# A change to a kernel

A Trainium2 kernel in raw Bass. Each change is traced through the code before it is run; then its result is given, and at the end why.

## The inputs

From the reference program:

~~~python
D_MODEL = 1024
BATCH = 1
SEQ = 512
DEPTH = 2
GRID_W = 64
CTX_LEN = 256
N_EVEN = (DEPTH + 1) // 2
N_ODD = DEPTH // 2
EPS = 1e-6
ROPE_THETA = 10000.0
CONV_K = 5
Q_BLOCK = 128
DN_HEADS = 8
DN_DK = 128
DN_DV = 128
DN_CHUNK = 64
SSD_HEADS = 16
SSD_HEAD_DIM = 64
SSD_GROUPS = 2
SSD_STATE = 128
SSD_CHUNK = 128
SSD_INNER = SSD_HEADS * SSD_HEAD_DIM
DA_HEADS = 8
DA_DIM = 64
MLA_HEADS = 8
MLA_Q_RANK = 512
MLA_KV_RANK = 256
MLA_NOPE = 128
MLA_ROPE = 64
MLA_V = 128
FFN_HIDDEN = ((8 * D_MODEL + 3 * 256 - 1) // (3 * 256)) * 256
DN_QK = DN_HEADS * DN_DK
DN_VW = DN_HEADS * DN_DV
SSD_BC = SSD_GROUPS * SSD_STATE
EV_CONV = 2 * DN_QK + DN_VW + SSD_INNER + 2 * SSD_BC
EV_GATE = DN_VW + SSD_INNER
EV_SMALL = 4 * DN_HEADS + 2 * SSD_HEADS
EV_IN = EV_CONV + EV_GATE + EV_SMALL
EV_CONV_SPLITS = [DN_QK, 2 * DN_QK, 2 * DN_QK + DN_VW, 2 * DN_QK + DN_VW + SSD_INNER, 2 * DN_QK + DN_VW + SSD_INNER + SSD_BC]
EV_MIX = DN_VW + SSD_INNER
DA_QK = DA_HEADS * 2 * DA_DIM
~~~

The reference program's inputs, by name, type and shape:

~~~text
x: float32 [1, 512, 1024]
c: float32 [1, 1024]
ctx: float32 [1, 256, 1024]
c_ctx: float32 [1024]
ada_w: float32 [2, 1024, 6144]
ada_b: float32 [2, 6144]
norm_mix: float32 [2, 1024]
norm_ffn: float32 [2, 1024]
ffn_w_in: float32 [2, 1024, 5632]
ffn_w_out: float32 [2, 2816, 1024]
ev_w_in: float32 [1, 1024, 6720]
ev_conv_w: float32 [1, 5, 4608]
ev_conv_b: float32 [1, 4608]
dn_a_log: float32 [1, 2, 8]
dn_dt_bias: float32 [1, 2, 8]
dn_norm: float32 [1, 128]
ssd_a_log: float32 [1, 2, 16]
ssd_dt_bias: float32 [1, 2, 16]
ssd_d: float32 [1, 16]
ssd_norm: float32 [1, 1024]
ev_w_out: float32 [1, 2048, 1024]
od_w_in: float32 [1, 1024, 3904]
da_q_norm: float32 [1, 64]
da_k_norm: float32 [1, 64]
da_lambda: float32 [1, 4, 64]
da_sub_norm: float32 [1, 128]
mla_q_a_norm: float32 [1, 512]
mla_w_uq: float32 [1, 512, 1536]
mla_kv_a_norm: float32 [1, 256]
mla_w_ukv: float32 [1, 256, 2048]
mla_q_norm: float32 [1, 192]
mla_k_norm: float32 [1, 192]
od_w_out: float32 [1, 2048, 1024]
~~~

## The kernel

This version passes the check below. Parts that the changes do not touch are left out, as marked.

~~~python
import math
from contextlib import ExitStack
import numpy as np
import concourse.bass as bass
from concourse import mybir
P = 128
D = 1024
KD = D // P
LAT = 512
CTX = 256
T = LAT + CTX
HALF = T // 2
NT = T // P
# ... lines 14 to 33 left out
C_UF = 128
C_UB = 256
C_IND = 384
C_BLK = 416
C_LATER = 672
C_EARLIER = 800
# ... lines 40 to 42 left out
C_ALL = C_SIN + LAT
# ... lines 44 to 75 left out
def constants():
# ... lines 77 to 80 left out
    out[:, C_UF:C_UF + P] = lower
    out[:, C_UB:C_UB + P] = upper
# ... lines 83 to 126 left out
ADDED = {r: [(k, parts) for k, parts in SQUARED[r] if 0 < k < KD - 1] for r in (1, 2, 3)}
ADDED0 = {r: sum(len(ADDED[x]) for x in range(1, r)) for r in (1, 2, 3)}
SPLIT0 = {r: sum(KD - WHOLE[x] for x in range(1, r)) for r in (1, 2, 3)}
# ... lines 130 to 136 stand in the diff
          "ss_su": ("rec_su", 20), "ss_ssum": ("dn_ss", 2), "sd_turn": ("dn_x6", 12), "sd_bc": ("dn_y5", 12), "sd_tok": ("dn_kv", 24),
          "sd_gf": ("dn_gg", 10), "sd_e": ("dn_e", 12), "sd_rhs": ("dn_rhs", 24), "sd_rha": ("dn_sq", 4),
          "ss_sq": ("dn_orec", 12), "ss_ln": ("dn_oln", 12), "ss_root": ("dn_og", 12), "sd_high": ("dn_y6", 12),
# ... lines 140 to 182 left out
    S = schedule()
# ... lines 184 to 227 left out
def build(nc, a, out, scr):
# ... lines 229 to 231 left out
    S = schedule()
    whole = ExitStack()
    table = {}
    def sig(name):
        name = SHARED[name][0] if name in SHARED else name
        if name not in table:
            table[name] = whole.enter_context(nc.semaphore(name))
        return table[name]
    def past(name):
        return SHARED[name][1] if name in SHARED else 0
    def tile(stack, name, shape, dt=f32):
        return stack.enter_context(nc.sbuf_tensor(name, [P] + shape, dt))
    with whole:
        cst = tile(whole, "cst", [C_ALL])
# ... lines 246 to 258 left out
        gcol = gone[:, 0:30 * 48].rearrange("p (x t n) -> p x t n", x=5, t=NT)
# ... lines 260 to 262 left out
        ps = whole.enter_context(nc.psum_tensor("ps", [P, 8, 512], f32))
        ident = cst[:, C_ID:C_ID + P]
# ... lines 265 to 267 left out
        blk = cst[:, C_BLK:C_BLK + P]
        cos, sin = cst[:, C_COS:C_COS + LAT], cst[:, C_SIN:C_SIN + LAT]
        tri = (cst[:, C_UF:C_UF + P], cst[:, C_UB:C_UB + P])
        diag = cst[:, C_DIAG:C_DIAG + P]
        strict = (cst[:, C_LATER:C_LATER + P], cst[:, C_EARLIER:C_EARLIER + P])
# ... lines 273 to 365 left out
            dout = ktok[:, :, :].rearrange("p c n -> p (c n)").rearrange("p (h t) -> p h t", h=4)
            oacc = dv[:, :, :].rearrange("p h t -> p (h t)").rearrange("p (c h n) -> p c h n", c=NT, h=4)
            R6 = dv[:, :, :].rearrange("p h t -> p (h t)")[:, 0:24 * 64].rearrange("p (s n) -> p s n", n=64)
# ... lines 369 to 380 stand in the diff
        srsb = place("srs", 144, [2, P])
        srs = [srsb[:, j, :] for j in range(2)]
        ecs = [place(f"ecs{j}", 44 + 2 * j, [512]) for j in range(2)]
        cbd = place("cbd", 14, [P + NT * 32])
        cbf, dte = cbd[:, 0:P], cbd[:, P:P + NT * 32].rearrange("p (t n) -> p t n", t=NT)
        grows, heads_of = place("grows", 32, [T], f32r), place("heads_of", 72, [32 * 64], f32r)
        MhL, MhC = place("MhL", 32, [16, LAT], f32r), place("MhC", 80, [16, CTX], f32r)
        MlL, MlC = place("MlL", 64, [8, LAT], f32r), place("MlC", 96, [8, CTX], f32r)
        G0h, G0l = place("G0h", 80, [4, T], f32r), place("G0l", 92, [4, T], f32r)
        Tb = [tuple(place(f"T{n}{j}", 104 + 12 * j + 6 * x, [4, HALF], f32r) for x, n in enumerate("hl")) for j in range(3)]
        sg, hd, adl = place("sg", 140, [T]), place("hd", 143, [T]), place("adl", 146, [2, D])
        first_sum, gate_sum, up_sum = place("first_sum", 154, [HALF])[:, :], gone[:, 0:HALF], gone[:, HALF:T]
        junk = place("junk", 140, [D])[:, :]
        weight_sums = {1: place("sum1", 30, [512])[:, :], 3: place("sum3", 14, [512])[:, :], 6: gone[:, T:T + 512]}
        spare = [place(f"spare{j}", kb, [2, HALF])[:, :, :] for j, kb in enumerate((86, 89, 98, 101))]
# ... lines 396 to 398 left out
        das, dak, mkh, mkl, mqh, mql, mrs = ([place(f"{n}{j}", at + (b0, b1)[j], shape, f32r) for j in range(2)] for n, at, b0, b1, shape in (
            ("das", 0, 64, 81, [2, LAT]), ("dak", 8, 64, 81, [2, T]), ("mkh", 0, 2, 95, [T]), ("mkl", 3, 2, 95, [T]),
            ("mqh", 0, 10, 101, [LAT]), ("mql", 2, 10, 101, [LAT]), ("mrs", 4, 10, 101, [LAT])))
        krh, krl = place("krh", 26, [T], f32r), place("krl", 29, [T], f32r)
        av, mv = [place("av0", 18, [T]), place("av1", 138, [T])], [place("mv0", 21, [T]), place("mv1", 78, [T])]
        prb = [place(f"prb{j}", 120 + 6 * j, [2, T]) for j in range(3)]
        pT = [place(f"pT{j}", 109 + 2 * j, [4, P]) for j in range(4)]
        stats = place("stat", 146, [24])
# ... lines 407 to 426 left out
        def load_slab(sp, n, i):
            w = width(n, i)
            sp.wait_ge(sig("slab_lo"), 2 * i + n + 1)
            for x in range(2):
                h = slice(x * w // 2, (x + 1) * w // 2)
# ... lines 432 to 445 left out
        def hi_slab(act, n, i, before=None):
# ... lines 447 to 459 left out
        def product(pe, pair, use, lhs, rhs, k, w, m=P, order=None, ready=None, cols=None, done="gemm_done", span=None):
            if use is not None:
                pe.wait_ge(sig(f"gemm_evac{pair}"), use + 1)
            for s, c in enumerate(order or range(k)):
# ... lines 464 to 467 left out
                for b, at, t0, t1 in cols or (EVEN if w == T else ((0, 0, 0, w),)):
                    o = ps[0:m, 2 * pair + b, at:at + t1 - t0]
# ... lines 470 to 560 left out
        def pe_fo(pe, grp, first, n):
            n0, ns, u0, c0 = S[f"fo0{grp}"]
            def chunk(k, **more):
                slot, at = (n0 + k // 2) % 2, (k % 2) * P
# ... lines 565 to 576 left out
        def pe_fo_split(pe):
            n0, ns, u0, c0 = S["fo05"]
            first, n = sum(GROUPS[0][:5]), GROUPS[0][5]
            def chunk(k, j, **more):
# ... lines 581 to 587 left out
                at = (k % 2) * P
# ... lines 589 to 650 left out
        def pe_setup(pe):
# ... lines 652 to 670 left out
            for b in range(ADA_FIRST + 3):
                if b < ADA_FIRST:
                    pe_ada_rows(pe, b % 2, b, 16 * (b // 2) + 16)
                if 1 <= b <= ADA_FIRST:
                    if b == 1:
                        pe.wait_ge(sig("rstd_ln"), 1)
# ... lines 677 to 713 left out
        def pe_deltanet(pe, g):
# ... lines 715 to 753 left out
            pe.wait_ge(sig("dn_w"), past("dn_w") + 3 * g + 2)
# ... lines 755 to 773 left out
            def far(q, c):
# ... lines 775 to 777 left out
                for h in range(4):
                    for d in range(2):
                        near, away = slice(64 * d, 64 * d + 64), slice(64 - 64 * d, 128 - 64 * d)
# ... lines 781 to 783 left out
            def corner(q, c):
# ... lines 785 to 788 left out
                for h in range(4):
                    for d in range(2):
                        near, away = slice(64 * d, 64 * d + 64), slice(64 - 64 * d, 128 - 64 * d)
# ... lines 792 to 794 left out
            pe.wait_ge(sig("dn_w"), past("dn_w") + 3 * g + 3)
# ... lines 796 to 819 left out
            for k in range(NT):
                cs = [ORDER[d][k] for d in range(2)]
                if k:
                    for bank, src, name in ((0, dk, "rec_ks"), (2, dq, "rec_qs")):
                        for d in range(2):
                            tc = slice(cs[d] * P, (cs[d] + 1) * P)
# ... lines 826 to 887 left out
        def scol(j, c, d, g, h0=0, n=8):
            at = 16 + 16 * d + 8 * g + h0
            return gcol[:, j, c, at:at + n]
        def pe_ssd(pe):
# ... lines 892 to 898 stand in the diff
                done = sum(len(x) for slot, x in SFIN.items() if slot + 1 < n - 2)
                if done:
                    pe.wait_ge(sig("ss_ln"), past("ss_ln") + done)
# ... lines 902 to 906 left out
                g, c = SITEMS[n]
                pe.wait_ge(sig("sd_tok"), past("sd_tok") + 2 * n + 1)
                nc.tensor.transpose(ps[:, 0, 0:P], sB[g][:, c * P:(c + 1) * P], ident).then_inc(sig("sd_tr"), 1)
# ... lines 910 to 922 stand in the diff
                pe.wait_ge(sig("sd_m"), past("sd_m") + 2 * n + 2)
                pe.wait_ge(sig("sd_tok"), past("sd_tok") + 2 * n + 2)
                if n:
                    pe.wait_ge(sig("sd_yi"), past("sd_yi") + n)
                for h in range(8):
                    half = slice(64 * (h % 2), 64 * (h % 2) + 64)
                    ins = nc.tensor.matmul(ps[half, 4, (h // 2) * P:(h // 2 + 1) * P], xtok[:, g, c, h * 64:(h + 1) * 64],
                                           GM[n % 3][:, h, :], start=True, stop=True, tile_position=(0, 64 * (h % 2)))
                ins.then_inc(sig("sd_y"), 1)
            def read(slot, d):
# ... lines 933 to 936 left out
                tc = slice(c * P, (c + 1) * P)
# ... lines 938 to 945 left out
            def spread(slot, d):
# ... lines 947 to 950 left out
                tc = slice(c * P, (c + 1) * P)
# ... lines 952 to 956 left out
                for j in range(4):
                    at = 16 * g + 8 * d + 2 * j
                    ins = nc.tensor.matmul(ps[:, 6, j * P:(j + 1) * P], heads_of[0:64, 64 * at:64 * at + P],
# ... lines 960 to 987 left out
            for c in range(NT):
                for x in range(2):
                    ins = nc.tensor.matmul(ps[32 * x:32 * x + 32, 5 + c // 4, (c % 4) * P:(c % 4) * P + P], gcol[:, 2, c, 16:48], ident,
                                           start=True, stop=True, tile_position=(0, 32 * x))
# ... lines 992 to 1039 left out
        def latent(t, k):
            at = LAT * min(k, 4) + T * max(k - 4, 0)
            return t[:, at:at + (LAT if k < 4 else T)]
# ... lines 1043 to 1118 left out
        def pe_attention(pe):
            def scores(i, n):
                kind, hh, x = ITEMS[n % 12]
                if x == 0:
                    name, count = (f"da_in{hh}", 64) if kind == "da" else (f"ml_in{hh}", 96)
                    pe.wait_ge(sig(name), past(name) + count * (i + n // 12) + count)
                    if kind == "ml":
                        pe.wait_ge(sig("kr_in"), past("kr_in") + 64)
# ... lines 1127 to 1227 left out
        def pe_seven(pe, grp):
            n0, ns, u0, c0 = S[f"fi0{grp}"]
            for s in range(ns):
                x = 4 * (grp - 1) + s
                for q, bank in enumerate(SEVEN):
# ... lines 1233 to 1244 left out
                    if x == 0 and q in (1, 2, 3, 5):
                        pe.wait_ge(sig("t_lo"), past("t_lo") + (8 if q == 5 else 6))
                    h, l, o = piece(Wh, q), piece(Wl, q), ps[:, bank, 0:HALF]
                    for k in range(4):
                        at = slice(P * k, P * k + P)
# ... lines 1250 to 1298 left out
        def act_sums(act, r, w, wides, ready=None, weights=None):
# ... lines 1300 to 1313 left out
            nc.scalar.activation(rstd[:, 0:w], banks(6, 2, w), ACT.Ln, scale=1.0 / D, bias=epsc[:, 0:1]).then_inc(sig("rstd_ln"), 1)
            act.wait_ge(sig("rstd_ln"), r + 1)
            nc.scalar.activation(rstd[:, 0:w], rstd[:, 0:w], ACT.Exp, scale=-0.5).then_inc(sig("rstd_done"), 1)
# ... lines 1317 to 1338 left out
        def act_root(act, r, x):
            t0, t1 = HALVES[r][x]
            act.wait_ge(sig("nq_ss"), 2 * (r - 1) + x + 1)
            nc.scalar.activation(nrs[:, t0:t1], ps[:, 6 + x, 0:t1 - t0], ACT.Ln, scale=1.0 / D, bias=epsc[:, 0:1]).then_inc(sig("nq_ln"), 1)
            act.wait_ge(sig("nq_ln"), 2 * (r - 1) + x + 1)
            nc.scalar.activation(nrs[:, t0:t1], nrs[:, t0:t1], ACT.Exp, scale=-0.5).then_inc(sig("nq_rs"), 1)
# ... lines 1345 to 1413 left out
        def act_in0(act, gates):
# ... lines 1415 to 1427 left out
            def silu_out(i, jj, cc):
# ... lines 1429 to 1434 left out
                act.dma_start(scr_p[:, ds(m, 1), 0:512], obuf[cc][:, 0:512].unsqueeze(1)).then_inc(sig(f"store{cc}"), 16)
                act.dma_start(scr_p[:, ds(m, 1), 512:T], obuf[cc][:, 514:770].unsqueeze(1)).then_inc(sig(f"store{cc}"), 16)
# ... lines 1437 to 1452 left out
            act.wait_ge(sig("edges"), 6)
# ... lines 1454 to 1456 left out
            def gate_body(i, last, taken=False):
                for jj in range(2):
                    if not (last and jj == 1) and not (taken and jj == 0):
                        hi_slab(act, n0 + 18 + jj + 1, i, before=4 * i + c0 + 36 + 2 * jj)
                    for cc in range(2):
                        if last and jj == 1 and cc == 1:
                            act.wait_ge(sig("cum_ready"), 6)
                            for j in (2, 3, 4):
                                nc.scalar.activation(gcol[:, j, :, :], gcol[:, j, :, :], ACT.Exp).then_inc(sig("cum_exp"), 1)
# ... lines 1466 to 1471 left out
                        act.dma_start(scr_p[:, ds(m, 1), 0:512], obuf[cc][:, 0:512].unsqueeze(1)).then_inc(sig(f"store{cc}"), 16)
                        act.dma_start(scr_p[:, ds(m, 1), 512:T], obuf[cc][:, 512:T].unsqueeze(1)).then_inc(sig(f"store{cc}"), 16)
            gate_body(0, False, True)
            loop(act, 4, gate_body, 1)
        def act_deltanet(act, g):
# ... lines 1477 to 1495 left out
            def scaled_values(c):
                for h in range(4):
                    ins = nc.scalar.activation(vtok[:, c, h * P:(h + 1) * P], ps[:, 7, h * P:(h + 1) * P], ACT.Copy,
                                               scale=kcol[:, 4 * c + h:4 * c + h + 1])
# ... lines 1500 to 1502 left out
            act.wait_ge(sig("dn_z"), past("dn_z") + 4 * g + 2)
# ... lines 1504 to 1508 left out
            nc.scalar.activation(kcol[:, :], kcol[:, :], ACT.Exp, scale=0.5).then_inc(sig("dn_kr"), 1)
# ... lines 1510 to 1523 left out
            act.wait_ge(sig("dn_w"), past("dn_w") + 3 * g + 3)
            for q in range(NT):
                act.wait_ge(sig("dn_x5"), 6 * g + q + 1)
                nc.scalar.activation(X5[q][:, :, :].rearrange("p h n -> p (h n)"), ps[:, q, 0:128], ACT.Copy, scale=-1.0)\
                    .then_inc(sig("dn_xe5"), 1)
            def far_taken(q):
# ... lines 1530 to 1532 left out
                nc.scalar.activation(X6[q % 2][:, :, :].rearrange("p h n -> p (h n)"), ps[:, q % 2, 0:256], ACT.Copy, scale=-1.0)\
                    .then_inc(sig("dn_xe6"), 1)
            def corner_taken(q, c):
                act.wait_ge(sig("dn_y6"), 6 * g + q + 1)
                for d in range(2):
                    near, away = slice(64 * d, 64 * d + 64), slice(64 - 64 * d, 128 - 64 * d)
# ... lines 1539 to 1541 left out
            act.wait_ge(sig("dn_z"), past("dn_z") + 4 * g + 4)
# ... lines 1543 to 1562 left out
            def rooted(f):
                c = FINAL[f][0]
                if f < 2:
                    act.wait_ge(sig("dn_osum"), 6 * g + f + 1)
                    act.wait_ge(sig("dn_qe"), 2 * g + 1)
                    for h in range(4):
                        ins = nc.scalar.activation(osum[:, c, h:h + 1], osum[:, c, h:h + 1], ACT.Ln, scale=1.0 / P,
                                                   bias=qcol[:, 4 * c + h:4 * c + h + 1])
                    ins.then_inc(sig("dn_oln"), 1)
                else:
                    act.wait_ge(sig("dn_oq"), past("dn_oq") + 4 * g + f - 1)
                    nc.scalar.activation(osum[:, c, :], osum[:, c, :], ACT.Ln, scale=1.0 / P).then_inc(sig("dn_oln"), 1)
                act.wait_ge(sig("dn_oln"), 6 * g + f + 1)
                nc.scalar.activation(orst[:, c, :], osum[:, c, :], ACT.Exp, scale=-0.5).then_inc(sig("dn_orec"), 1)
            def scaled(f):
# ... lines 1578 to 1581 left out
                for h in range(4):
                    ins = nc.scalar.activation(oacc[:, c, h, :], oacc[:, c, h, :], ACT.Copy, scale=orst[:, c, h:h + 1])
                ins.then_inc(sig("dn_on"), 1)
            for k in range(NT):
# ... lines 1586 to 1594 left out
                if k:
                    for d in range(2):
# ... lines 1597 to 1599 left out
                        for h in range(4):
                            ins = nc.scalar.activation(to[d][:, h, :], ps[:, 2 + d, h * P:(h + 1) * P], ACT.Copy,
                                                       scale=dgg[2][:, d, c, h:h + 1])
# ... lines 1603 to 1611 left out
        def act_ssd(act):
# ... lines 1613 to 1618 left out
                act.wait_ge(sig("sd_tr"), past("sd_tr") + 2 * n + 2)
                nc.scalar.activation(Btok[:, g, c, :], ps[:, 0, 0:P], ACT.Copy).then_inc(sig("sd_tok"), 1)
            def mask(n):
# ... lines 1622 to 1629 stand in the diff
                act.wait_ge(sig("sd_cb"), past("sd_cb") + 2 * n + 1)
                if n >= 3:
                    act.wait_ge(sig("sd_y"), past("sd_y") + n - 2)
                for h in range(8):
                    ins = nc.scalar.activation(GM[n % 3][:, h, :], cbf[:, :], ACT.Copy, scale=dts[:, c, 8 * g + h:8 * g + h + 1])
# ... lines 1635 to 1645 left out
            def rooted(x):
# ... lines 1647 to 1650 left out
                nc.scalar.activation(srs[n % 2], ps[:, sum_bank(n), 0:P], ACT.Ln, scale=1.0 / 512,
                                     bias=epsc[:, 0:1]).then_inc(sig("ss_ln"), 1)
                act.wait_ge(sig("ss_ln"), past("ss_ln") + n + 1)
                nc.scalar.activation(srs[n % 2], srs[n % 2], ACT.Exp, scale=-0.5).then_inc(sig("ss_root"), 1)
# ... lines 1655 to 1724 left out
        def act_late(act, name, i, jj):
# ... lines 1726 to 1729 left out
            for c in range(per):
                j = c if per == 2 else jj
                act.wait_ge(sig("ada_taken"), late_taken(name, u + c - 1))
                act.dma_start(adl[:, j, :].unsqueeze(1), a["ada"].rearrange("b p n -> p b n")[:, ds(ADA_IN0 + half, 1), j * D:(j + 1) * D])\
# ... lines 1734 to 1747 left out
        def act_tokens(act, b, js):
            for j in js:
                dst = Hh[:, 2 * b:2 * b + 2, HALF:T] if j == 3 else Tb[j][0][:, 2 * b:2 * b + 2, :]
                act.wait_ge(sig("t_b"), past("t_b") + 8 * b + (6, 3, 5, 8)[j])
                nc.scalar.activation(dst, token_sum(b, j), ACT.Copy).then_inc(sig("t_hi"), 1)
# ... lines 1753 to 1776 left out
        def act_ffn(act, layer, w):
            gh = Gh if layer else G0h
            for grp, n in enumerate(GROUPS[layer]):
                name = f"fi{layer}{grp}"
                def hidden(i, jj, u0):
# ... lines 1782 to 1790 left out
                    nc.scalar.activation(gh[:, ds(2 * i + jj, 1), 0:w], prod[:, 0:w].unsqueeze(1), ACT.Copy)\
# ... lines 1792 to 1821 left out
        def act_attention(act):
            def exps(i, n):
# ... lines 1824 to 1827 left out
                for x in range(2):
                    ins = nc.scalar.activation(prb[n % 3][:, x, :], banks(b0, 3, 2 * T)[:, x * T:(x + 1) * T], ACT.Exp,
                                               bias=st[:, x:x + 1], scale=1.0 if kind == "da" else 192 ** -0.5,
# ... lines 1831 to 1873 left out
        def scalar_program(act):
# ... lines 1875 to 1881 left out
            act.wait_ge(sig("graw_in"), 16)
# ... lines 1883 to 1888 left out
            def gates():
                act.wait_ge(sig("gate_step"), 3)
                nc.scalar.activation(bet[:, :, :], gts[:, :, 0:16], ACT.Exp, scale=-1.0).then_inc(sig("gate_exp"), 1)
                nc.scalar.activation(spw[1][:, :, :], spw[1][:, :, :], ACT.Exp).then_inc(sig("gate_exp"), 1)
                nc.scalar.activation(alog[:, :], alog[:, :], ACT.Exp).then_inc(sig("gate_exp"), 1)
                nc.scalar.activation(lam[:, 2:4], lam[:, 0:2], ACT.Exp).then_inc(sig("gate_exp"), 1)
            act_in0(act, gates)
            phase_end(act, "act")
            for g in range(2):
                phase_begin(act, 1 + g)
                act_deltanet(act, g)
                phase_end(act, "act")
            phase_begin(act, 3)
            act_ssd(act)
            act_out(act, "out0", 1)
            act_ffn(act, 0, T)
            act_qkv1(act)
# ... lines 1906 to 1909 left out
            for s in range(10):
                if s < 8:
                    nc.scalar.activation(Ah[:, 8 + s, :], att[:, 8 + s, :], ACT.Copy).then_inc(sig("an_hi"), 1)
                if 0 < s < 9:
# ... lines 1914 to 1917 left out
                    nc.scalar.activation(ar, ps[:, 4 + (s - 1) % 2, :], ACT.Ln, scale=1.0 / P, bias=epsc[:, 0:1]).then_inc(sig("an_root"), 1)
                    act.wait_ge(sig("an_root"), past("an_root") + s)
                    nc.scalar.activation(ar, ar, ACT.Exp, scale=-0.5).then_inc(sig("an_rec"), 1)
# ... lines 1921 to 1925 left out
        def stored_free(eng, e):
            if e >= 4:
                x = STORED[e - 4]
                if x[3] == "unit":
                    eng.wait_ge(sig("un_lo"), past("un_lo") + x[4] + 1)
# ... lines 1931 to 1937 left out
        def act_qkv1(act):
# ... lines 1939 to 1959 left out
            def rooted(x):
# ... lines 1961 to 1970 left out
                nc.scalar.activation(rs, banks(6, 2, w), ACT.Ln, scale=1.0 / (UNITS[m][2] if unit else 512 if m == 3 else 256),
                                     bias=epsc[:, 0:1]).then_inc(sig("un_root" if unit else "la_root"), 1)
                rooted_by(act, y)
                nc.scalar.activation(rs, rs, ACT.Exp, scale=-0.5).then_inc(sig("un_rec" if unit else "la_rec"), 1)
            def unit_high(x):
# ... lines 1976 to 1980 left out
                nc.scalar.activation(uh[m % 2][:, 0:w], ebuf[e % 4][:, 0:w], ACT.Copy, scale=DA_SCALE if m < 8 else 1.0)\
                    .then_inc(sig("un_hi"), 1)
# ... lines 1983 to 2020 left out
        def masked(pool, g, x):
# ... lines 2022 to 2024 left out
            nc.gpsimd.tensor_tensor(rhs[x % 8][:, :, :], tri[d].unsqueeze(1).broadcast_to([P, 4, P]),
                                    dgg[0][:, d, INTRA[q], :].unsqueeze(2).broadcast_to([P, 4, P]), ALU.mult)\
                .then_inc(sig("dn_rhs"), 1)
        def pool_deltanet(pool, g):
# ... lines 2029 to 2031 left out
            for j in (0, 2, 3, 4):
                nc.gpsimd.tensor_copy(dgg[j][:, :, :, :],
                                      gcol[:, j, :, 0:16].rearrange("p c (d x) -> p d c x", d=2)[:, :, :, ds(4 * g, 4)])\
# ... lines 2035 to 2046 left out
            nc.gpsimd.memset(KEc[:, :, 24:32], 0.0).then_inc(sig("dn_z"), 1)
# ... lines 2048 to 2050 left out
            nc.gpsimd.memset(Vall[:, :, :, :].rearrange("p d i n -> p (d i n)"), 0.0).then_inc(sig("dn_z"), 1)
            for q, c in enumerate(INTRA):
# ... lines 2053 to 2055 left out
                if q == 4:
                    pool.wait_ge(sig("dn_ss"), g + 1)
                    nc.gpsimd.memset(TTs[:, :, 1, :, :], 0.0).then_inc(sig("dn_z"), 2)
# ... lines 2059 to 2062 left out
                for d in range(2):
                    nc.gpsimd.tensor_tensor(ATs[:, c, d, :, :], ATs[:, c, 1, :, :], tri[d].unsqueeze(1).broadcast_to([P, 4, P]), ALU.mult)\
# ... lines 2065 to 2070 left out
            pool.wait_ge(sig("dn_w"), past("dn_w") + 3 * g + 3)
            for c in INTRA:
                nc.gpsimd.tensor_tensor(TTs[:, c, 0, :, :].rearrange("p h (b n) -> p h b n", b=4),
                                        WT0c[:, :, 4 * c:4 * c + 4].rearrange("p n s -> p s n").unsqueeze(2).broadcast_to([P, 4, 4, BS]),
                                        diag.rearrange("p (b n) -> p b n", b=4).unsqueeze(1).broadcast_to([P, 4, 4, BS]), ALU.mult)\
                    .then_inc(sig("dn_tx0"), 1)
            for k in range(NT):
                for d in range(2):
                    c = ORDER[d][k]
                    if 0 < k < NT - 1:
# ... lines 2081 to 2083 left out
                        nc.gpsimd.tensor_tensor(Sst[d][:, :, :], Sst[d][:, :, :],
                                                dgg[4][:, d, c, :].unsqueeze(2).broadcast_to([P, 4, P]), ALU.mult)\
                            .then_inc(sig("rec_sd"), 1)
                for d in range(2):
                    c = ORDER[d][k]
                    if k < NT - 1:
# ... lines 2090 to 2092 left out
                        nc.gpsimd.tensor_tensor(vs[d][:, :, :], vn[d][:, :, :],
                                                dgg[3][:, d, c, :].unsqueeze(2).broadcast_to([P, 4, P]), ALU.mult)\
                            .then_inc(sig("rec_vs"), 1)
            for f in (2, 3):
# ... lines 2097 to 2099 left out
                nc.gpsimd.tensor_tensor(osum[:, c, :], osum[:, c, :], ksm[:, 4 * c:4 * c + 4], ALU.add)\
                    .then_inc(sig("dn_oq"), 1)
            for f in (2, 3):
# ... lines 2103 to 2105 left out
                    pool.wait_ge(sig("dn_on"), 6 * g + 2)
                nc.gpsimd.tensor_tensor(oacc[:, c, :, :], oacc[:, c, :, :], orst[:, c, :].unsqueeze(2).broadcast_to([P, 4, P]), ALU.mult)\
                    .then_inc(sig("dn_on"), 1)
# ... lines 2109 to 2120 stand in the diff
                    return
                g, k, d, c = x
                pool.wait_ge(sig("ss_ch"), past("ss_ch") + READS.index((g, k, d)) + 1)
                h = hst[g][d][:, :].rearrange("p (h n) -> p h n", h=8)
                nc.gpsimd.tensor_tensor(h, h, scol(4, c, d, g).unsqueeze(2).broadcast_to([P, 8, 64]), ALU.mult).then_inc(sig("ss_sd"), 1)
            def scaled(slot, d):
# ... lines 2127 to 2133 left out
                at = 16 * d + 8 * g
                nc.gpsimd.tensor_tensor(sxs[g][d][:, :].rearrange("p (h n) -> p h n", h=8),
                                        xtok[:, g, c, :].rearrange("p (h n) -> p h n", h=8),
                                        dte[:, c, at:at + 8].unsqueeze(2).broadcast_to([P, 8, 64]), ALU.mult).then_inc(sig("ss_x"), 1)
            def gated(x):
                g, c = x
                reads, items = y_touch(c, g)
                pool.wait_ge(sig("ss_acc"), past("ss_acc") + reads)
                pool.wait_ge(sig("sd_yi"), past("sd_yi") + items)
# ... lines 2143 to 2148 stand in the diff
            for i in range(-1, max(SFIN) + 1):
                faded(i, 0)
                if i + 2 < 2 * NT:
# ... lines 2152 to 2170 left out
        def pool_ffn0(pool):
# ... lines 2172 to 2184 left out
            for c0, done, name in ((1024, past("st_hi") + 121, "st"), (0, n + 1, "slab")):
                cols = slice(c0, c0 + 1024)
# ... lines 2187 to 2189 left out
        def gpsimd_program(pool):
# ... lines 2191 to 2203 left out
            for j in range(2):
                for e in (0, 514, 772):
                    nc.gpsimd.memset(ubuf[j][:, e:e + 2], 0.0).then_inc(sig("edges"), 1)
# ... lines 2207 to 2209 left out
                    lo_slab(pool, jj + 1, i)
            lo_slab(pool, 1, 12)
# ... lines 2212 to 2217 stand in the diff
            lo_slab(pool, S["out0"][0] + 2, 0)
            pool_stage(pool, "out0", first=1)
# ... lines 2220 to 2251 left out
        def dve_gains(dve, r):
            layer, part, gain = NORM_OF[r]
            c, n = 48 * layer + 8 * part, 1 if r == 3 else 2
            nc.vector.scalar_tensor_tensor(amod[:, 0:n, :], mod[:, 0:n, c + 8:c + 16], 1.0,
                                           vec[:, gain:gain + 8].unsqueeze(1).broadcast_to([P, n, 8]), ALU.add, ALU.mult)\
# ... lines 2257 to 2288 left out
        def dve_ada(dve, u, half, j, x):
# ... lines 2290 to 2295 left out
            if x:
                dve.wait_ge(sig("ada_taken"), 2 * u + ADA_TAKEN + 2)
                nc.vector.tensor_tensor(mod[:, :, ds(u + 16, 1)], macc[:, :, j:j + 1],
                                        vec[:, ds(u + 16, 1)].unsqueeze(1).broadcast_to([P, 2, 1]), ALU.add).then_inc(sig("mod_evac"), 1)
        def dve_late(dve, name, i, jj):
# ... lines 2301 to 2315 left out
            at = slice(0, 2) if per == 2 else slice(jj, jj + 1)
            nc.vector.tensor_tensor(mod[:, 0:two, ds(u + 2 * ADA_IN0, per)], macc[:, 0:two, at],
                                    vec[:, ds(u + 2 * ADA_IN0, per)].unsqueeze(1).broadcast_to([P, two, per]), ALU.add)\
                .then_inc(sig("mod_evac"), 1)
        def dve_mod_first(dve, b):
            dve.wait_ge(sig("ada_sum"), b + 1)
            nc.vector.tensor_tensor(mod[:, :, b:b + 9:8], ps[:, 6 + b % 2, 0:4].rearrange("p (c x) -> p x c", x=2),
                                    vec[:, b:b + 9:8].unsqueeze(1).broadcast_to([P, 2, 2]), ALU.add).then_inc(sig("mod_evac"), 1)
            dve.wait_ge(sig("mod_evac"), b + 3)
            nc.vector.scalar_tensor_tensor(amod[:, :, b:b + 1], mod[:, :, b + 8:b + 9], 1.0,
                                           vec[:, V_NMIX + b:V_NMIX + b + 1].unsqueeze(1).broadcast_to([P, 2, 1]),
                                           ALU.add, ALU.mult).then_inc(sig("amod_done"), 1)
            dve.wait_ge(sig("amod_done"), b + 1)
        def dve_gate_sums(dve, link):
# ... lines 2330 to 2333 left out
            link(nc.vector.tensor_tensor(x[:, :, :], gts[:, :, 16:64], gbias[:, :].unsqueeze(1).broadcast_to([P, NT, 48]), ALU.add))
            link(nc.vector.scalar_tensor_tensor(ax[:, :, :].rearrange("p c n -> p (c n)"), x[:, :, :].rearrange("p c n -> p (c n)"),
                                                -1.0, x[:, :, :].rearrange("p c n -> p (c n)"), ALU.mult, ALU.min))
        def dve_gate_logs(dve, link):
            f = [t[:, :, :].rearrange("p c n -> p (c n)") for t in spw]
            dve.wait_ge(sig("gate_exp"), 4)
# ... lines 2340 to 2349 left out
        def dve_gate_steps(dve, link):
            link(nc.vector.tensor_copy(dts[:, :, :], spw[5][:, :, 16:48]))
            link(nc.vector.tensor_tensor(gcol[:, 1, :, :], spw[5][:, :, :], alog[:, :].unsqueeze(1).broadcast_to([P, NT, 48]), ALU.mult))
            link(nc.vector.tensor_scalar(gcol[:, 0, :, :], gcol[:, 1, :, :], -1.0, None, ALU.mult))
# ... lines 2354 to 2370 left out
        def dve_in0(dve):
# ... lines 2372 to 2379 left out
            dve.wait_ge(sig("edges"), 6)
# ... lines 2381 to 2395 left out
        def dve_deltanet(dve, g):
            sv = past("dn_sv") + SV * g
            dve.wait_ge(sig("dn_gg"), 5 * g + 5)
            dve.wait_ge(sig("dn_z"), past("dn_z") + 4 * g + 1)
# ... lines 2400 to 2428 left out
            for j in range(BS - 1):
# ... lines 2430 to 2432 left out
                for d, (rows, pivot, cols) in enumerate(spans):
                    if j:
                        dve.wait_ge(sig("dn_sv"), sv + 4 * j + 7 + d)
                    nc.vector.tensor_tensor(held[d], Bs[d][:, rows, pivot].broadcast_to([P, n, j + 1]),
                                            V[d][:, pivot, cols].broadcast_to([P, n, j + 1]), ALU.mult).then_inc(sig("dn_sv"), 1)
# ... lines 2438 to 2441 left out
            for d in range(2):
                nc.vector.transpose(Wc[d], V[d].rearrange("p i n -> p n i")).then_inc(sig("dn_w"), 1)
            for d in range(2):
                ins = nc.vector.transpose(WTc[d], V[d])
            ins.then_inc(sig("dn_w"), 1)
            dve.wait_ge(sig("dn_z"), past("dn_z") + 4 * g + 4)
# ... lines 2448 to 2472 left out
            for k in range(NT):
# ... lines 2474 to 2490 left out
                if k == NT - 1:
                    dve.wait_ge(sig("ld_dz"), 16 * g + 16)
# ... lines 2493 to 2509 left out
            dve.wait_ge(sig("dn_oq"), past("dn_oq") + 4 * g + 2)
            for f in (4, 5):
# ... lines 2512 to 2518 left out
                nc.vector.tensor_tensor(osum[:, c, :], osum[:, c, :], ksm[:, 4 * c:4 * c + 4], ALU.add)\
                    .then_inc(sig("dn_oq"), 1)
# ... lines 2521 to 2529 left out
        def dve_ssd(dve):
            begun = {}
            def kept(n):
# ... lines 2533 to 2535 left out
                nc.vector.tensor_tensor(cbf[:, :], ps[:, 1, 0:P], tri[0], ALU.mult).then_inc(sig("sd_cb"), 1)
                nc.vector.tensor_tensor(ps[:, 1, 0:P], ps[:, 1, 0:P], tri[1], ALU.mult).then_inc(sig("sd_cb"), 1)
# ... lines 2538 to 2721 left out
        def dve_token_lows(dve, b, js):
            for j in js:
                h, l = (t[:, 2 * b:2 * b + 2, HALF:T] for t in (Hh, Hl)) if j == 3 else (t[:, 2 * b:2 * b + 2, :] for t in Tb[j])
                dve.wait_ge(sig("t_hi"), past("t_hi") + 1 + (6 + b if j == 3 else 3 * b + (1, 2, 0).index(j)))
                nc.vector.tensor_tensor(l, token_sum(b, j), h.bitcast(f32), ALU.subtract).then_inc(sig("t_lo"), 1)
        def dve_tokens(dve, b, steps):
            def half(c, t0):
                return tuple(t[:, c + 2 * b:c + 2 * b + 2, t0:t0 + HALF].bitcast(f32) for t in (Hh, Hl))
            def step(n, after, o, x, y, op, free=None):
# ... lines 2731 to 2734 left out
                if b and free:
                    dve.wait_ge(sig("t_lo"), past("t_lo") + free)
# ... lines 2737 to 2765 left out
        def dve_seven(dve, grp):
            n0, ns, u0, c0 = S[f"fi0{grp}"]
            for s in range(ns):
# ... lines 2769 to 2772 left out
                if x == 0:
                    dve.wait_ge(sig("t_lo"), past("t_lo") + 8)
# ... lines 2775 to 2853 left out
        def dve_qkv1(dve):
# ... lines 2855 to 2888 left out
            def unit_low(x):
# ... lines 2890 to 2892 left out
                dve.wait_ge(sig("un_hi"), past("un_hi") + m + 1)
# ... lines 2894 to 2899 left out
                ins.then_inc(sig("un_lo"), 1)
# ... lines 2901 to 2977 left out
        def vector_program(dve):
# ... lines 2979 to 2986 left out
            for b in range(ADA_FIRST + 1):
                if b < ADA_FIRST:
                    dve_ada_taken(dve, b % 2, b)
                if b:
                    k = b - 1
                    dve_mod_first(dve, k)
                    if k == 0:
                        dve.wait_ge(sig("rstd_done"), 1)
# ... lines 2995 to 2999 left out
            link = Link(dve, "cum_ready")
            def sums(b):
                return ps[:, 4 + b, 0:NT * 48].rearrange("p (c n) -> p c n", n=48)
            for b, c0, c1 in ((0, 0, 8), (0, 16, 32), (1, 8, 16), (1, 32, 48)):
                link(nc.vector.tensor_copy(gcol[:, 2, :, c0:c1], sums(b)[:, :, c0:c1]))
            link(nc.vector.tensor_tensor(gcol[:, 3, :, :], sums(2), gcol[:, 2, :, :], ALU.subtract))
            link(nc.vector.tensor_copy(gcol[:, 4, :, :], sums(2)))
# ... lines 3007 to 3038 left out
        def sp_stage(sp, name, start=0):
# ... lines 3040 to 3060 left out
        def sync_program(sp):
# ... lines 3062 to 3073 left out
            sp.dma_start(graw[:, :], a["gate_w"]).then_inc(sig("graw_in"), 16)
            load_ada(sp, 0)
            load_ada(sp, 1)
            sp.dma_start(cst[:, :], a["consts"]).then_inc(sig("consts_in"), 16)
# ... lines 3078 to 3093 left out
            for g in range(2):
# ... lines 3095 to 3100 left out
                    sp.wait_ge(sig("dn_ot"), 6)
                    store_dn(sp, 0)
                sp.dma_start(dv[:, :, :], scr_p[:, 4 * g + 16:4 * g + 20, :]).then_inc(sig("ld_dv"), 16)
# ... lines 3104 to 3109 stand in the diff
            phase_begin(sp, 3)
            for g in range(2):
                sp.dma_start(sz[g][:, :, :], scr_p[:, 4 * g + 44:4 * g + 48, :]).then_inc(sig("sd_z"), 16)
# ... lines 3113 to 3131 left out
            for n in range(n0, S["out1"][0] + 1):
                early = "rows" if n >= S["ukv1"][0] + 6 else None
                for x in STORED:
                    if (x[1], x[3]) == (n - 1, early):
# ... lines 3136 to 3138 left out
                for x in STORED:
                    if x[1] == n - 1 and x[3] != early:
# ... lines 3141 to 3196 left out
            for k in range(KD):
                sp.wait_ge(sig(f"gemm_evac{k % 2}"), u0 + k // 2 + 2)
                sp.dma_start(out[k], xT[:, k, 0:LAT]).then_inc(sig("out_done"), 16)
            sp.wait_ge(sig("out_done"), past("out_done") + 16 * KD)
# ... lines 3201 to 3214 left out
        def rope_keys(sp):
            for part, name in enumerate(("chunks", "lows")):
                for half in range(2):
                    sp.dma_start((krh, krl)[part][64 * half:64 * half + 64, :].bitcast(f32), scr[name][36, 0:64, :]).then_inc(sig("kr_in"), 16)
# ... lines 3219 to 3231 left out
        def store_chunk(sp, x):
# ... lines 3233 to 3238 left out
            else:
                first, w = UNITS[m][0:2]
                for name, t, dst in (("un_hi", uh, "chunks"), ("un_lo", ul, "lows")):
# ... lines 3242 to 3285 left out
~~~

## The check

Each version is built for the chip and then run in the instruction-level simulator with its race detector on. The run must end, and the outputs must be finite and agree with the reference within bounds. A version can fail by a data race, a semaphore race, a deadlock, NaN or inf, wrong values, a read of memory that it has not written, or a refusal by the build. The simulator fills memory that was never written with NaN and refuses most reads of bytes that still belong to an earlier tile.

## Change 1, to the kernel above

~~~diff
--- before.py
+++ after.py
@@ -130,7 +130,7 @@
 NORM_OF = {1: (0, 3, V_NFFN), 2: (1, 0, V_NMIX + 8), 3: (1, 3, V_NFFN + 8)}
 SHARED = {"st_s": ("sq_done", 8), "st_hi": ("sq_used", 8), "st_lo": ("sq_used2", 8), "st_done": ("hi_done", 8), "st_m1": ("mod_done", 8),
           "st_u": ("lo_even", 4), "st_v": ("lo_odd", 4), "st_sl": ("mdl_shift", 4), "st_hd": ("tap0", 36), "t_b": ("cum_sums", 1),
-          "t_hi": ("cum_ready", 6), "t_lo": ("ld_dz", 32), "dn_oq": ("graw_in", 16), "out_done": ("x_in0", 16), "kr_in": ("x_in2", 16), "un_hi": ("rstd_ln", 1), "un_lo": ("rstd_done", 1), "uh0": ("sd_in0", 48), "uh1": ("sd_in1", 48), "dn_z": ("gate_exp", 4), "dn_w": ("edges", 6),
+          "t_hi": ("cum_ready", 6), "t_lo": ("ld_dz", 32), "dn_oq": ("graw_in", 16), "out_done": ("x_in0", 16), "kr_in": ("x_in2", 16), "un_hi": ("rstd_ln", 1), "un_lo": ("rstd_done", 1), "uh0": ("sd_in0", 80), "uh1": ("sd_in1", 48), "dn_z": ("gate_exp", 4), "dn_w": ("edges", 6),
           "dn_r6": ("gate_hi", 1), "dn_tx0": ("silu_c", 2), "late_c": ("gate_hi", 3), "dn_yy": ("cum_exp", 3), "dn_tx1": ("gate_rows", 1), "dn_qk": ("gates_done", 1),
           "dn_kc": ("gate_turned", 1), "dn_sv": ("gate_step", 26), "dn_ks": ("gate_lo", 1), "dn_kr": ("lam_step", 1),
           "sd_tr": ("dn_tr", 12), "sd_d": ("dn_d", 12), "sd_y": ("dn_kk", 12), "ss_ch": ("rec_ks", 20),
@@ -369,12 +369,14 @@
         def place(name, kb, shape, dt=f32):
             with ExitStack() as st:
                 if kb:
-                    tile(st, f"{name}_at", [256 * kb])
+                    tile(st, f"{name}_at", [int(256 * kb)])
                 return tile(st, name, shape, dt)
         xtok, Btok = place("xtok", 48, [2, NT, 512]), place("Btok", 8, [2, NT, P])
         GM = [place(f"GM{j}", 80 + 4 * j, [8, P]) for j in range(3)]
         sz, szl = ([place(f"{n}{g}", 104 + 12 * g, [4, T], dt) for g in range(2)] for n, dt in (("sz", f32), ("szl", f32r)))
-        srhs = [place(f"srhs{j}", 16 * (j // 4) + 2 * (j % 4), [4, P]) for j in range(8)]
+        srhs = [place(f"srhs{j}", 16 * (j // 4) + 2 * (j % 4), [2, 4, 64]) for j in range(8)]
+        within_mask, within_sums = place("within_mask", 154, [64]), place("within_sums", 154.25, [64])
+        halves_of = place("halves_of", 154.5, [NT, 2, 16])
         hst = [[place(f"hst{g}{d}", 36 + 4 * g + 2 * d, [512]) for d in range(2)] for g in range(2)]
         sxs = [[place(f"sxs{g}{d}", 24 + 4 * g + 2 * d, [512]) for d in range(2)] for g in range(2)]
         ssq = [place(f"ssq{j}", 140 + 2 * j, [4, P]) for j in range(2)]
@@ -892,7 +894,7 @@
             def turned(n):
                 g, c = SITEMS[n]
                 tc = slice(c * P, (c + 1) * P)
-                pe.wait_ge(sig(f"sd_in{g}"), 48)
+                pe.wait_ge(sig(f"sd_in{g}"), 48 if g else 80)
                 if n:
                     pe.wait_ge(sig("sd_tok"), past("sd_tok") + 2 * n)
                     pe.wait_ge(sig("sd_gm"), past("sd_gm") + 2 * n)
@@ -910,13 +912,22 @@
             def exponents(n, f):
                 if n:
                     pe.wait_ge(sig("sd_m"), past("sd_m") + 2 * n - 1 + f)
-                for d in range(2):
-                    if f and d:
-                        pe.wait_ge(sig("sd_rha"), past("sd_rha") + n + 1)
-                    else:
-                        pe.wait_ge(sig("sd_rhs"), past("sd_rhs") + 3 * n + 2 * f + d + 1)
-                    ins = nc.tensor.matmul(ps[:, 2 + f, :], strict[d], srhs[(4 * n + 2 * f + d) % 8][:, :, :].rearrange("p h n -> p (h n)"),
-                                           start=(d == 0), stop=(d == 1))
+                own, cross = srhs[(4 * n + 2 * f) % 8], srhs[(4 * n + 2 * f + 1) % 8]
+                at = ps[:, 2 + f, :].rearrange("p (h n) -> p h n", h=4)
+                early, late = slice(0, 64), slice(64, P)
+                pe.wait_ge(sig("sd_rhs"), past("sd_rhs") + 3 * n + 2 * f + 1)
+                nc.tensor.matmul(at[early, :, early], within_sums[:, :], own[:, 0, :, :].rearrange("p h n -> p (h n)"),
+                                 start=True, stop=True, tile_position=(0, 0))
+                if f:
+                    pe.wait_ge(sig("sd_rha"), past("sd_rha") + n + 1)
+                else:
+                    pe.wait_ge(sig("sd_rhs"), past("sd_rhs") + 3 * n + 2)
+                nc.tensor.matmul(at[late, :, early], strict[1][:, late], cross[:, 1, :, :].rearrange("p h n -> p (h n)"),
+                                 start=True, stop=True, tile_position=(0, 64))
+                nc.tensor.matmul(at[early, :, late], strict[0][:, early], cross[:, 0, :, :].rearrange("p h n -> p (h n)"),
+                                 start=True, stop=True, tile_position=(0, 0))
+                ins = nc.tensor.matmul(at[late, :, late], within_sums[:, :], own[:, 1, :, :].rearrange("p h n -> p (h n)"),
+                                       start=True, stop=True, tile_position=(0, 64))
                 ins.then_inc(sig("sd_d"), 1)
             def within(n):
                 g, c = SITEMS[n]
@@ -1622,8 +1633,10 @@
                 g, c = SITEMS[n]
                 if n >= 2:
                     act.wait_ge(sig("sd_d"), past("sd_d") + 2 * n - 2)
-                for h in range(4):
-                    ins = nc.scalar.activation(srhs[(4 * n + 3) % 8][:, h, :], tri[1], ACT.Copy, scale=scol(0, c, 1, g, 4 + h, 1))
+                for x in range(2):
+                    for h in range(4):
+                        ins = nc.scalar.activation(srhs[(4 * n + 3) % 8][:, x, h, :], cst[:, C_UF + 64 + 64 * x:C_UF + 128 + 64 * x], ACT.Copy,
+                                                   scale=scol(0, c, x, g, 4 + h, 1))
                 ins.then_inc(sig("sd_rha"), 1)
             def forward(n):
                 g, c = SITEMS[n]
@@ -2109,12 +2122,18 @@
         def pool_ssd(pool):
             def mask(n, x):
                 g, c = SITEMS[n]
-                f, d = x // 2, x % 2
+                f = x // 2
                 if n >= 2:
                     pool.wait_ge(sig("sd_d"), past("sd_d") + 2 * n - 3 + f)
-                nc.gpsimd.tensor_tensor(srhs[(4 * n + x) % 8][:, :, :], tri[d].unsqueeze(1).broadcast_to([P, 4, P]),
-                                        scol(0, c, d, g, 4 * f, 4).unsqueeze(2).broadcast_to([P, 4, P]), ALU.mult)\
-                    .then_inc(sig("sd_rhs"), 1)
+                at = 8 * g + 4 * f
+                if x % 2:
+                    which = cst[:, C_UF + 64:C_UB + 64].rearrange("p (x n) -> p x n", x=2)
+                    sums = gcol[:, 0, c, 16:48].rearrange("p (x h) -> p x h", x=2)[:, :, at:at + 4]
+                else:
+                    which = within_mask[:, :].unsqueeze(1).broadcast_to([P, 2, 64])
+                    sums = halves_of[:, c, :, at:at + 4]
+                nc.gpsimd.tensor_tensor(srhs[(4 * n + x) % 8][:, :, :, :], which.unsqueeze(2).broadcast_to([P, 2, 4, 64]),
+                                        sums.unsqueeze(3).broadcast_to([P, 2, 4, 64]), ALU.mult).then_inc(sig("sd_rhs"), 1)
             def faded(slot, d):
                 x = unit(slot, d, first=1, last=NT - 2)
                 if x is None:
@@ -2143,6 +2162,7 @@
                 pool.wait_ge(sig("sd_z"), 32)
                 v = sx[g][:, :, c * P:(c + 1) * P]
                 nc.gpsimd.tensor_tensor(v, v, sz[g][:, :, c * P:(c + 1) * P], ALU.mult).then_inc(sig("ss_zm"), 1)
+            pool.wait_ge(sig("sd_in0"), 80)
             for x in range(3):
                 mask(0, x)
             nc.gpsimd.tensor_tensor(dte[:, :, :], dts[:, :, :], gcol[:, 3, :, 16:48], ALU.mult).then_inc(sig("sd_dte"), 1)
@@ -2212,6 +2232,11 @@
             phase_end(pool, "pool")
             for g in range(2):
                 pool_deltanet(pool, g)
+                if g:
+                    for d, x in ((0, slice(0, 64)), (1, slice(64, P))):
+                        nc.gpsimd.tensor_copy(within_mask[x, :], tri[d][x, x])
+                        nc.gpsimd.tensor_copy(within_sums[x, :], strict[d][x, x])
+                        nc.gpsimd.tensor_copy(halves_of[x, :, d, :], gcol[x, 0, :, 16 + 16 * d:32 + 16 * d])
                 phase_end(pool, "pool")
             phase_begin(pool, 3)
             pool_ssd(pool)
@@ -3104,6 +3129,9 @@
                 sp.dma_start(sx[g], scr_p[:, 4 * g + 24:4 * g + 28, :]).then_inc(sig(f"sd_in{g}"), 16)
                 for t, m in ((sB[g], 32 + g), (sC[g], 34 + g)):
                     sp.dma_start(t, scr["chunks"][m]).then_inc(sig(f"sd_in{g}"), 16)
+                if not g:
+                    sp.dma_start(halves_of[64:P, :, 0, :], gcol[0:64, 0, :, 32:48]).then_inc(sig("sd_in0"), 16)
+                    sp.dma_start(halves_of[0:64, :, 1, :], gcol[64:P, 0, :, 16:32]).then_inc(sig("sd_in0"), 16)
                 sp.wait_ge(sig("dn_tt"), 6 * g + 6)
                 sp.dma_start(zbuf[:, :, :], scr_p[:, 4 * g + 36:4 * g + 40, :]).then_inc(sig("ld_dz"), 16)
             store_dn(sp, 1)
~~~

### Trace

1. Hunks in order.
- `SHARED`: base of `uh0` on `sd_in0` goes from 48 to 80.
- `place` accepts fractional KiB. `srhs[j]` becomes [2, 4, 64]. New `within_mask` (154), `within_sums` (154.25), `halves_of` (154.5, [6, 2, 16]).
- PE `turned`: waits `sd_in0` 80, `sd_in1` 48.
- PE `exponents`: four 64×64-block matmuls into bank 2+f; `sd_rhs`, `sd_rha`, `sd_d`.
- ACT `mask`: eight activations fill `srhs[(4n+3)%8]`.
- Pool `mask`: new operands for slots 4n, 4n+1, 4n+2.
- Pool waits `sd_in0` 80 before `mask(0, x)`.
- Pool: six copies after `pool_deltanet(pool, 1)`.
- SP: two SBUF-to-SBUF DMAs into `halves_of` on `sd_in0`, at g = 0.

2. Count on `sd_in0`. At g = 0 SP issues `sx`, `sB`, `sC` and the two new DMAs: 5 × 16 = 80. Can 80 be met early? The Trainium skill, "DMA: Bandwidth & Descriptors", warns that DMAs sharing a semaphore fill each other's counts. 80 is the total of all five, so only full completion reaches it. `sd_in1` keeps three DMAs, 48. The base `("sd_in0", 80)` agrees. A leftover wait for 48 on `sd_in0` would be ambiguous; the only printed one is the line the diff changes.

3. Bytes. `srhs[j]` is 512 floats before and after, 2 KiB. `within_mask` covers 157696–157952, `within_sums` 157952–158208, and `halves_of` (192 floats, 768 B) 158208–158976. `first_sum` at 154 with 384 floats ends at 159232, so the top of SBUF use does not rise. `adl` (146, 8 KiB) ends exactly at 157696. `int(256 * 154.25)` = 39488 and `int(256 * 154.5)` = 39552 are exact. The new tiles alias `first_sum`, whose uses are left out. They are written while DeltaNet runs, and the extent of the DeltaNet tiles is left out too.

4. Writers of the new names. The Pool copies write `within_mask[x, :]` and `within_sums[x, :]` for partitions 0:64 (d = 0) and 64:128 (d = 1), which is every byte. For `halves_of`, Pool writes [0:64, :, 0] and [64:128, :, 1]; the DMAs write [64:P, :, 0] and [0:64, :, 1]. The four quarters are disjoint and complete, so Pool and DMA never share a byte. Each Pool copy keeps input and output on the same partitions in SBUF; the partition shift goes through DMA, with dim 0 as the partition.

5. Order of those writes. The DMA quarters reach Pool by `pool.wait_ge(sig("sd_in0"), 80)`, placed before the first `mask`. The six copies carry no `then_inc`. After them come `phase_end(pool, "pool")` and `phase_begin(pool, 3)`, and only then the Pool read of `within_mask`. PE reads `within_sums` after `sd_rhs` 1, an increment on a later Pool instruction. Is the Pool-to-Pool read ordered? It rests on `phase_end` and `phase_begin`, whose bodies are left out. The same holds for the DMAs' source `gcol[:, 0]`, written by DVE in `dve_gate_steps`: SP's waits at the head of the g loop are left out. The DMAs follow the `dv` load from `scr_p`. No printed line rewrites `gcol[:, 0]` afterwards.

6. Slots and waits, relative to `past`. Pool `mask(n, x)` increments `sd_rhs` to 3n+x+1; ACT increments `sd_rha` to n+1.
- n = 0, f = 0: own slot 0 waits 1, cross slot 1 waits 2. For f = 1, own slot 2 waits 3 and cross slot 3 waits `sd_rha` 1.
- n = 1: slots 4, 5, 6, 7; waits 4, 5, 6 and `sd_rha` 2.
- n = 6: slots 0–3; waits 19, 20, 21 and 7.
- n = 11: slots 44 % 8 = 4 to 7; waits 34, 35, 36 and 12.
Each wait equals the producer's count. For overwrites, `exponents(n-2, f)` brings `sd_d` to 2n−3+f, which Pool waits for; ACT waits 2n−2, the f = 1 value. At n = 2 these are 1, 1, 2 and 2. The increment sits on the fourth matmul, and the Trainium skill, "TensorE: Matmul & The Clock Gate", states that matmuls complete in program order. The `sd_m` wait protecting bank 2+f is kept.

7. PSUM flags. All four matmuls use `start=True` in one bank. Does a later one spoil an earlier one? The Trainium skill, "PSUM — Partial Sum Buffer", states that the first-matmul flag clears written-bits over the bank and the written quadrants, not the data. The third matmul clears bits on quadrants 0–1, where the first result stays readable, and nothing accumulates onto it. Early/late partitions times early/late columns cover all 128 × 512 values. All four contract over 128 rows, so there is one row tile. Column positions 0 and 64 match the output's start partition. Output [64, 4, 64] and moving [128, 256] hold 256 columns each; how the builder compares these shapes is not printed.

8. Values. The old result is out[i,h,j] = Σk strict0[k,i]·tri0[k,j]·a0[k,h] + strict1[k,i]·tri1[k,j]·a1[k,h]. The mask definitions are left out. In `within`, `GM` is the moving operand, so partition is source and column is target, and `forward` uses `cbf` masked by `tri[0]`. That gives tri0 = (k ≤ j), with `C_LATER` as k > i, and the mirror for d = 1.
- (early, early): rows 0:64 give strict0·tri0·a0[k]. Rows 64:128 give strict1[k,64+i]·tri1[k,64+j]·`gcol[k-64, 0, c, 32:48]`. By shift invariance this is the backward term on early rows.
- (late, late): `halves_of[0:64, :, 1]` = `gcol[64:P, 0, :, 16:32]` = a0[64+k], and rows 64:128 hold a1[k]. Both terms lie inside the late half.
- (late, early): forward needs k > i ≥ 64 and k ≤ j < 64, which is empty. The backward term uses `strict[1][:, late]` with `cross[:, 1]`.
- (early, late): the mirror, `strict[0][:, early]` with `cross[:, 0]`.
`which` is columns 192:320, so x = 0 is tri0[:, 64:128] and x = 1 is tri1[:, 0:64], as those blocks need. `sums` picks column 16+16x+8g+4f, equal to `scol(0, c, x, g, 4f)`; for g = 1, f = 1, `at:at+4` = 12:16 stays in range. ACT reads columns 192+64x : 256+64x with `scol(0, c, x, g, 4+h, 1)`, the same product for f = 1. The sums reproduce the old ones.

9. Weighing. Counts, coverage, PSUM flags and arithmetic close on printed lines, and no printed line yields a fault. Some points rest on omitted code, among them the unsignalled Pool copies across the phase boundary, aliasing at 154 KiB during DeltaNet, and the builder's view of the strided output. The riskiest new access is Pool's read of `halves_of`. Its DMA quarters are closed by `pool.wait_ge(sig("sd_in0"), 80)`, and its copied quarters lie behind `phase_end(pool, "pool")`. The forecast is a pass, with a data race the likeliest alternative.

Verdict before the run: it passes the check (chance of passing: 62 in 100).

### Result

The version failed with a data race.

~~~text
RaceCondition: Serialization hazard (Pool instruction with Q7 core 4 reading SBUF partitions 64-79 then Pool instruction with Q7 core 0 reading SBUF partitions 64-79): the earlier instruction is Pool instruction #187 and engine Pool is only synchronized with Pool instructions through #185 when the current instruction issues; two Q7 cores both reading, or both writing, the same 16 SBUF partitions at the same time can corrupt data and hang the Pool engine (seen on trn2 hardware). Make the Pool engine wait for the earlier instruction's completion before it issues the current one.
Earlier instruction:
I-6169 :  PL TensorTensor wait:S[dn_orec]>=10 out=[dt.float32@dv_set+512:[[3072, 128], [1, 512]]] in=[dt.float32@dv_set+512:[[3072, 128], [1, 512]], dt.float32@orst_set+4:[[24, 128], [1, 4], [0, 128]]] op=AluOpType.mult  update:S[dn_on]++1
Current instruction:
I-6173 :  PL TensorCopy out=[dt.float32@within_mask_set+4096:[[64, 64], [1, 64]]] in=[dt.float32@cst_set+133440:[[2080, 64], [1, 64]]] 
~~~

## Trying a fix

The message names two Pool reads of partitions 64-79. I-6169, the `oacc` product counted by `dn_on`, starts at partition 0, so core 4 serves them; I-6173, the d = 1 copy into `within_mask[x, :]`, starts at 64, so core 0 does. Pool is synchronized only through #185, while I-6169 is #187. The added slices from 64 set this off. The repair tried here makes Pool wait for its `dn_on` increments before them; 12, likely the total of six per g, leaves no ambiguity. In the reverse crossing, from those copies to the full-width `mask`, the copies carry no `then_inc`, and the bodies of `phase_end` and `phase_begin` are left out. Signalling both `halves_of` copies by 8 on `sd_in0`, which Pool already awaits there, orders it without another semaphore; 80 becomes 96 at both waits and in the `uh0` base.

~~~diff
--- before.py
+++ after.py
@@ -131,5 +131,5 @@
 SHARED = {"st_s": ("sq_done", 8), "st_hi": ("sq_used", 8), "st_lo": ("sq_used2", 8), "st_done": ("hi_done", 8), "st_m1": ("mod_done", 8),
           "st_u": ("lo_even", 4), "st_v": ("lo_odd", 4), "st_sl": ("mdl_shift", 4), "st_hd": ("tap0", 36), "t_b": ("cum_sums", 1),
-          "t_hi": ("cum_ready", 6), "t_lo": ("ld_dz", 32), "dn_oq": ("graw_in", 16), "out_done": ("x_in0", 16), "kr_in": ("x_in2", 16), "un_hi": ("rstd_ln", 1), "un_lo": ("rstd_done", 1), "uh0": ("sd_in0", 80), "uh1": ("sd_in1", 48), "dn_z": ("gate_exp", 4), "dn_w": ("edges", 6),
+          "t_hi": ("cum_ready", 6), "t_lo": ("ld_dz", 32), "dn_oq": ("graw_in", 16), "out_done": ("x_in0", 16), "kr_in": ("x_in2", 16), "un_hi": ("rstd_ln", 1), "un_lo": ("rstd_done", 1), "uh0": ("sd_in0", 96), "uh1": ("sd_in1", 48), "dn_z": ("gate_exp", 4), "dn_w": ("edges", 6),
           "dn_r6": ("gate_hi", 1), "dn_tx0": ("silu_c", 2), "late_c": ("gate_hi", 3), "dn_yy": ("cum_exp", 3), "dn_tx1": ("gate_rows", 1), "dn_qk": ("gates_done", 1),
           "dn_kc": ("gate_turned", 1), "dn_sv": ("gate_step", 26), "dn_ks": ("gate_lo", 1), "dn_kr": ("lam_step", 1),
@@ -895,5 +895,5 @@
                 g, c = SITEMS[n]
                 tc = slice(c * P, (c + 1) * P)
-                pe.wait_ge(sig(f"sd_in{g}"), 48 if g else 80)
+                pe.wait_ge(sig(f"sd_in{g}"), 48 if g else 96)
                 if n:
                     pe.wait_ge(sig("sd_tok"), past("sd_tok") + 2 * n)
@@ -2163,5 +2163,5 @@
                 v = sx[g][:, :, c * P:(c + 1) * P]
                 nc.gpsimd.tensor_tensor(v, v, sz[g][:, :, c * P:(c + 1) * P], ALU.mult).then_inc(sig("ss_zm"), 1)
-            pool.wait_ge(sig("sd_in0"), 80)
+            pool.wait_ge(sig("sd_in0"), 96)
             for x in range(3):
                 mask(0, x)
@@ -2234,8 +2234,10 @@
                 pool_deltanet(pool, g)
                 if g:
+                    pool.wait_ge(sig("dn_on"), 12)
                     for d, x in ((0, slice(0, 64)), (1, slice(64, P))):
                         nc.gpsimd.tensor_copy(within_mask[x, :], tri[d][x, x])
                         nc.gpsimd.tensor_copy(within_sums[x, :], strict[d][x, x])
-                        nc.gpsimd.tensor_copy(halves_of[x, :, d, :], gcol[x, 0, :, 16 + 16 * d:32 + 16 * d])
+                        nc.gpsimd.tensor_copy(halves_of[x, :, d, :], gcol[x, 0, :, 16 + 16 * d:32 + 16 * d])\
+                            .then_inc(sig("sd_in0"), 8)
                 phase_end(pool, "pool")
             phase_begin(pool, 3)
~~~

Waiting for `dn_on` 12 completes both `oacc` products before core 0 touches partition 64, and `sd_in0` 96 completes the copies before `mask` returns to full width. The sum is five DMAs times 16 plus two copies times 8. The risks are a left-out wait on `sd_in0` or a different `dn_on` total, and a fault at 154 KiB that the first one hid. The printed counts favour a pass. Chance of passing: 73 in 100.

The patched version passed the check.

The pass confirms that the reported pair is closed and that the counts 96 and 12 are met; the patched version was not run on a chip. The `dn_on` total of six per g was a guess at left-out lines. Waiting for 12 likely awaits ACT's products too and also holds the d = 0 copies, which is more order than the pair needs. The `sd_in0` hunks were not tested alone: `phase_end(pool, "pool")`, left out, may already order `mask`.

## Why change 1 failed

The rule comes from the message: two Q7 cores may not both read, or both write, the same 16 partitions at once; the reported pair reads different tensors. The Trainium skill, "GPSIMD Engine Reference", agrees that consecutive Pool instructions are no barrier between cores. Before the change, the printed Pool compute instructions all started at partition 0, so one core kept the same partitions throughout. The message states corruption and a Pool hang seen on trn2.

The trace in hindsight. Step 4 cleared the copies with "Each Pool copy keeps input and output on the same partitions in SBUF". That sentence is true, but the step did not ask which Q7 core serves each partition, and gave no weight to the start partition 64 of the d = 1 copies.

For the copies, step 5 looked only forward, to `phase_end` and `phase_begin`. No step visited the Pool instruction before the copies, although the `oacc` multiply that increments `dn_on` is printed, and no printed wait on `dn_on` stands between it and a copy on `slice(64, P)`.

Step 9 named a data race as the likeliest alternative, but called the later read of `halves_of` the riskiest access, which is not the reported pair. Its words "no printed line yields a fault" were false. The counts of steps 2, 3 and 6 recount correctly for the version that they trace. The patched version keeps the six copies on Pool and the new mask and matmul operands, and changes only waits, increments and the `uh0` base.

To carry over. When a change adds a Pool compute instruction, count the Q7 cores from the start partition of each operand, and do the same for the Pool instructions before and after it. Operands with the same start partition give those partitions to the same core and do not raise this hazard.
